# A change to a kernel

A Trainium2 kernel in raw Bass for eight cores. Each change is traced through the code before it is run; then its result is given, and at the end why.

## The inputs

From the reference program:

~~~python
D_MODEL = 1024
BATCH = 4
SEQ = 4096
DEPTH = 1
GRID_W = 64
NA_HEADS = 8
NA_HEAD_DIM = 64
NA_WIDTH = NA_HEADS * NA_HEAD_DIM
NA_WIN_ROWS = 8
NA_WIN_COLS = 16
F_GROUPS = 4
F_GROUP_DIM = 128
F_WIDTH = F_GROUPS * F_GROUP_DIM
MEM_TOKENS = 256
MEM_HEADS = 4
MEM_HEAD_DIM = 128
MEM_WIDTH = MEM_HEADS * MEM_HEAD_DIM
N_BRANCHES = 3
D_FF = 4 * D_MODEL
IN_WIDTH = 3 * NA_WIDTH + F_WIDTH + MEM_WIDTH + N_BRANCHES * D_MODEL
EPS = 1e-6
NEG_INF = -1e30
def setup_inputs(seed: int = 0) -> dict:
    key = jax.random.key(seed)
    ks = jax.random.split(key, 20)
    f32 = jnp.float32
    def w(k, shape, fan_in):
        return jax.random.normal(k, shape, f32) * (fan_in ** -0.5)
    def gain(k, n):
        return 1.0 + 0.02 * jax.random.normal(k, (n,), f32)
    return {
        "x": jax.random.normal(ks[0], (BATCH, SEQ, D_MODEL), f32),
        "mem": jax.random.normal(ks[1], (BATCH, MEM_TOKENS, D_MODEL), f32),
        "norm1_g": gain(ks[2], D_MODEL),
        "w_in": w(ks[3], (D_MODEL, IN_WIDTH), D_MODEL),
        "b_gate": 0.01 * jax.random.normal(ks[4], (N_BRANCHES * D_MODEL,), f32),
        "na_q_g": gain(ks[5], NA_HEAD_DIM),
        "na_k_g": gain(ks[6], NA_HEAD_DIM),
        "na_rpb": 0.1 * jax.random.normal(ks[7], (NA_HEADS, 2 * NA_WIN_ROWS - 1, 2 * NA_WIN_COLS - 1), f32),
        "w_na_o": w(ks[8], (NA_WIDTH, D_MODEL), NA_WIDTH),
        "w_f": w(ks[9], (F_WIDTH, D_MODEL), F_WIDTH),
        "mem_norm_g": gain(ks[10], D_MODEL),
        "w_mem_kv": w(ks[11], (D_MODEL, 2 * MEM_WIDTH), D_MODEL),
        "mem_q_g": gain(ks[12], MEM_HEAD_DIM),
        "mem_k_g": gain(ks[13], MEM_HEAD_DIM),
        "w_mem_o": w(ks[14], (MEM_WIDTH, D_MODEL), MEM_WIDTH),
        "w_out": w(ks[15], (D_MODEL, D_MODEL), D_MODEL),
        "norm2_g": gain(ks[16], D_MODEL),
        "w_ff1": w(ks[17], (D_MODEL, D_FF), D_MODEL),
        "w_ff2": w(ks[18], (D_FF, D_MODEL), D_FF),
    }
~~~

## The kernel

This version passes the check below. Parts that the changes do not touch are left out, as marked.

~~~python
from contextlib import ExitStack
import numpy as np
import ml_dtypes
import concourse.bass as bass
import concourse.mybir as mybir
from concourse.bass_utils import run_bass_kernel_spmd
F32 = mybir.dt.float32
BF16 = mybir.dt.bfloat16
AF = mybir.ActivationFunctionType
ALU = mybir.AluOpType
EPS = 1e-6
NEG = -1e30
D = 1024
# ... lines 14 to 21 left out
V_G1, V_G2, V_GM, V_BG, V_QG, V_KG, V_MQG, V_MKG = 0, 8, 16, 24, 48, 49, 50, 51
NVEC = 64
NBLK = 17
MEM_BLK = 5
def _mixed(*lists):
    return [it for its in zip(*lists) for it in its]
def _tb(kind, tb):
    return [(kind, tb, hp) for hp in range(4)]
# ... lines 30 to 35 left out
NORMED = [i for i, it in enumerate(ITEMS) if it[0] in ("k", "q", "mk")]
UNIT = {i: u for u, i in enumerate(NORMED)}
# ... lines 38 to 52 left out
SB = [0]
for _n in range(64):
    SB.append(SB[-1] + (na_band(_n % 16)[1] + 1) // 2)
SCORE_BANKS, OUT_BANKS = (0, 1, 2, 7), (3, 4)
H0, H1 = slice(0, 64), slice(64, 128)
HT_OFF = 0
R1_OFF = 32768
KT_OFF, VA_OFF, QT_OFF = R1_OFF, R1_OFF + 9216, R1_OFF + 18576
KM_OFF, VM_OFF = R1_OFF + 26768, R1_OFF + 27792
W0 = R1_OFF + 28816
ARENA = W0 + 43008
def build():
# ... lines 65 to 71 left out
    wmq_d = dram("w_mq", [128, 8, 512], F32)
    wg_d = dram("w_gate", [8, 128, 4096], F32)
    w_f = dram("w_f", [512, D], F32)
    w_mem_kv = dram("w_mem_kv", [D, D], F32)
    w_out = dram("w_out", [D, D], F32)
# ... lines 77 to 88 left out
    with st:
        def sb(n, s, d):
            return st.enter_context(nc.sbuf_tensor(n, s, d))
        def sem(n):
            return st.enter_context(nc.semaphore(n))
# ... lines 94 to 99 left out
        vec = sb("vec", [128, NVEC], F32)
# ... lines 101 to 103 left out
        ps = [st.enter_context(nc.psum_tensor("ps%d" % i, [128, 512], F32)) for i in range(8)]
        psb = [p[:].bitcast(BF16) for p in ps]
        ident, blk64, ones, row_dft = cst[:, 0, :], cst[:, 1, :], cst[:, 2, :], cst[:, 3, :]
        HT = reg(HT_OFF, 32768).rearrange("p (k t) -> p k t", k=8)
        KT = reg(KT_OFF, 9216).rearrange("p (h t) -> p h t", h=4)
        Va = reg(VA_OFF, NFR * 520).rearrange("p (f h e) -> p f h e", f=NFR, h=8)
        QT = reg(QT_OFF, 8192).rearrange("p (h t) -> p h t", h=4)
        kmT = reg(KM_OFF, 1024).rearrange("p (h t) -> p h t", h=4)
        vm = reg(VM_OFF, 1024).rearrange("p (c d) -> p c d", c=2)
# ... lines 113 to 127 left out
        nab = [reg(o, 3328).rearrange("p (c q) -> p c q", c=26) for o in (W0 + 26624, W0 + 15616)]
# ... lines 129 to 133 left out
        wmq = reg(QT_OFF, 4096).rearrange("p (k c) -> p k c", k=8)
        mtq = [regf(QT_OFF + 4096 + 1024 * i, 512) for i in range(3)]
        omT = reg(W0 + 8192, 8192).rearrange("p (k t) -> p k t", k=4)
        mqb = [reg(W0 + 24576 + 512 * i, 512) for i in range(2)]
        pt = [reg(W0 + 25600 + 512 * i, 512) for i in range(4)]
        msq = [reg(W0 + 27648 + 512 * i, 512) for i in range(2)]
        mtf = [regf(W0 + 28672 + 1024 * i, 512) for i in range(4)]
        Z = reg(W0 + 16384, 8192).rearrange("p (m t) -> p m t", m=4)
# ... lines 142 to 144 left out
        Wf2 = reg(R1_OFF + 8192, 4096).rearrange("p (m c) -> p m c", m=4)
        wf = reg(R1_OFF + 12288, 4096).rearrange("p (g c) -> p g c", g=4)
        cwf = reg(R1_OFF + 16384, 11 * 128).rearrange("p (n c) -> p n c", n=11)
        wout = reg(R1_OFF + 12288, 8192).rearrange("p (k c) -> p k c", k=8)
        tmpf = [regf(R1_OFF + 20480 + 1024 * i, 512) for i in range(6)]
        mT = upper
        x1 = [regf(W0 + 8192 * ((tb + 3) % 4), 4096).rearrange("p (k t) -> p k t", k=8) for tb in range(4)]
        nsq = [reg(R1_OFF + 8192 + 512 * i, 512) for i in range(4)]
# ... lines 153 to 158 left out
        def h_rows(k, r0, n):
            return HT[:, k, r0 * 64:(r0 + n) * 64]
        d_cst = sem("d_cst")
        d_x = [sem("d_x%d" % i) for i in range(3)]
        d_xa = sem("d_xa")
        d_wqkv = [sem("d_wqkv%d" % i) for i in range(3)]
        d_wkv, d_wu = sem("d_wkv"), sem("d_wu")
        v_vec2, v_one = sem("v_vec2"), sem("v_one")
        a_sq, p_ss, a_ln, a_rs, v_h = sem("a_sq"), sem("p_ss"), sem("a_ln"), sem("a_rs"), sem("v_h")
        p_it, v_it = sem("p_it"), sem("v_it")
        f_sq, f_s, f_ln, f_ex = sem("f_sq"), sem("f_s"), sem("f_ln"), sem("f_ex")
        v_wu, g_qz, v_qz = sem("v_wu"), sem("g_qz"), sem("v_qz")
        d_nab, a_nab = [sem("d_nab%d" % i) for i in range(2)], sem("a_nab")
        p_s, a_e, v_pm, p_o = sem("p_s"), sem("a_e"), sem("v_pm"), sem("p_o")
        v_r, v_on, p_ot, a_ot = sem("v_r"), sem("v_on"), sem("p_ot"), sem("a_ot")
        p_u, v_u, p_x, a_x = sem("p_u"), sem("v_u"), sem("p_x"), sem("a_x")
        d_xo = [sem("d_xo%d" % i) for i in range(4)]
        d_xt, d_tab, p_z, az, vz = sem("d_xt"), sem("d_tab"), sem("p_z"), sem("a_z"), sem("v_z")
        d_wmq, p_mq, v_mq = sem("d_wmq"), sem("p_mq"), sem("v_mq")
# ... lines 178 to 184 stand in the diff
        p_x1, v_x1 = sem("p_x1"), sem("v_x1")
        n_sq, n_s, n_ln, n_rs, v_ht = sem("n_sq"), sem("n_s"), sem("n_ln"), sem("n_rs"), sem("v_ht")
        d_w1, d_w2 = [sem("d_w1_%d" % i) for i in range(2)], [sem("d_w2_%d" % i) for i in range(2)]
# ... lines 188 to 193 stand in the diff
                e.wait_ge(az, 2 * b + (1 if i == 0 else 2))
            else:
                e.wait_ge(vz, 3 * b + i)
        def sync_prog(e):
            e.dma_start(out=cst[:], in_=cst_d).then_inc(d_cst, 16)
            e.dma_start(out=vec[:], in_=vecs_d).then_inc(d_cst, 16)
            e.dma_start(out=xb[0][:, 0:1024], in_=xt_d[0][:, 0:1024]).then_inc(d_xa, 16)
            e.dma_start(out=xb[0][:, 1024:2048], in_=xt_d[0][:, 1024:2048]).then_inc(d_x[0], 16)
            for n in range(1, NBLK):
                if n == 2:
                    e.wait_ge(d_wqkv[2], 16)
                if n >= 3:
                    e.wait_ge(v_h, 8 * (n - 2))
                src = memt_d if n == MEM_BLK else xt_d[h_block(n)]
                e.dma_start(out=xb[n % 3], in_=src).then_inc(d_x[n % 3], 16)
            e.wait_ge(p_it, len(ITEMS))
            e.dma_start(out=ftab, in_=tab_d).then_inc(d_tab, 16)
            for i in range(32):
                e.wait_ge(a_x, i + 1)
# ... lines 213 to 220 left out
            e.dma_start(out=cwf, in_=cwf_d).then_inc(d_cwf, 16)
            def load_x(tb):
                for h in range(2):
                    e.dma_start(out=x1[tb][:, :, h * 256:(h + 1) * 256], in_=xt_d[2 * tb + h].rearrange("p (k t) -> p k t", k=8)).then_inc(d_xr[tb], 16)
            e.wait_ge(v_mo, 16)
# ... lines 226 to 229 left out
            for i in range(32):
                tb, d = i // 8, i % 8
                if d % 2 == 1 and i < 30:
                    e.wait_ge(v_f2, 7 * 32 + i + 1)
                    e.dma_start(out=y[tb, :, d - 1:d + 1, :], in_=x1[tb][:, d - 1:d + 1, :]).then_inc(d_y, 16)
                elif i >= 30:
                    e.wait_ge(v_f2, 7 * 32 + i + 1)
                    e.dma_start(out=y[tb, :, d, :], in_=x1[tb][:, d, :]).then_inc(d_y, 16)
            e.wait_ge(d_y, 17 * 16)
        def gpsimd_prog(e):
# ... lines 240 to 246 left out
            e.wait_ge(p_it, LAST_MEM + 1)
            e.dma_start(out=wuf, in_=wu_d[:, 0:4, :]).then_inc(d_wu, 16)
            e.wait_ge(v_wu, 4)
            e.dma_start(out=wuf, in_=wu_d[:, 4:8, :]).then_inc(d_wu, 16)
            e.wait_ge(v_wu, 8)
            e.dma_start(out=nab[0], in_=nab_d[0]).then_inc(d_nab[0], 16)
            e.wait_ge(p_it, LAST_Q + 1)
            e.memset(qzf[0].bitcast(F32), 0.0).then_inc(g_qz, 1)
            e.wait_ge(p_it, len(ITEMS))
            e.memset(qzf[1].bitcast(F32), 0.0).then_inc(g_qz, 1)
            for hp in range(1, 4):
                if hp == 1:
                    e.wait_ge(v_it, len(ITEMS))
                    e.wait_ge(v_h, 8 * NBLK)
# ... lines 261 to 269 stand in the diff
                e.dma_start(out=wg[dc], in_=wg_d[dc]).then_inc(d_wg[dc], 16)
            for i in range(16):
                e.wait_ge(m_cp, i + 1)
                if i >= 2:
                    e.wait_ge(m_s, i - 1)
                e.tensor_tensor(out=msq[i % 2], in0=mtq[i % 3], in1=mtq[i % 3], op=ALU.mult).then_inc(m_sq, 1)
            e.wait_ge(p_z, 20)
            e.dma_start(out=w1s[0], in_=w1_d[0]).then_inc(d_w1[0], 16)
            e.dma_start(out=w2s[0], in_=w2_d[0]).then_inc(d_w2[0], 16)
            e.wait_ge(p_wf, 8)
            e.dma_start(out=wout, in_=wview(w_out)).then_inc(d_wout, 16)
            for dc in range(2, 8):
                e.wait_ge(p_y, 12 * (dc - 1))
                e.dma_start(out=wg[dc % 2], in_=wg_d[dc]).then_inc(d_wg[dc % 2], 16)
            for grp in range(1, 8):
                s = grp % 2
                if grp == 1:
                    e.wait_ge(p_y, 96)
                    e.wait_ge(d_xr[3], 32)
                else:
                    e.wait_ge(p_f2, 32 * (grp - 1))
                e.dma_start(out=w1s[s], in_=w1_d[grp]).then_inc(d_w1[s], 16)
                e.dma_start(out=w2s[s], in_=w2_d[grp]).then_inc(d_w2[s], 16)
        def wait_bank_read(e, g):
            grp, i = g // 48, g % 48
            if i < 16:
                e.wait_ge(a_rl, 16 * grp + i + 1)
# ... lines 297 to 303 stand in the diff
            def token_sums(n):
                out = ps[7][:, (n % 2) * 256:(n % 2) * 256 + 256]
                if n == 0:
                    e.wait_ge(a_sq, 1)
                else:
                    e.wait_ge(a_sq, n + 2)
                if n >= 1:
                    e.wait_ge(a_ln, n)
                for k in range(8):
                    if n == 0 and k == 4:
                        e.wait_ge(a_sq, 2)
                    ins = e.matmul(out, lhsT=ones, rhs=sq[n % 2][:, k * 256:(k + 1) * 256], start=(k == 0), stop=(k == 7))
                ins.then_inc(p_ss, 1)
            def head_sums(i):
# ... lines 318 to 321 left out
                mat = ones if ITEMS[i][0] == "mk" else blk64
                e.matmul(ps[5 + u % 2][:, :n], lhsT=mat, rhs=hsq[u % 2][:, :n], start=True, stop=True).then_inc(f_s, 1)
            def project(i):
                kind, a, b = it = ITEMS[i]
                n = item_cols(it)
                out = ps[i % 5][:, :n]
# ... lines 328 to 335 left out
                for k in range(8):
                    if i == 0:
                        e.wait_ge(v_h, k + 1)
                    if kind == "v":
                        ins = e.matmul(out, lhsT=h_rows(k, 2 * a, 2), rhs=wqkv[2][:, k, :], start=(k == 0), stop=(k == 7))
                    elif kind == "mk":
                        ins = e.matmul(out, lhsT=wkv[:, k, b * 128:(b + 1) * 128], rhs=hm[:, k, :], start=(k == 0), stop=(k == 7))
                    elif kind == "mv":
                        ins = e.matmul(out, lhsT=hm[:, k, a * 128:(a + 1) * 128], rhs=wkv[:, k, 512:1024], start=(k == 0), stop=(k == 7))
                    else:
                        w = wqkv["qkv".index(kind)][:, k, b * 128:(b + 1) * 128]
                        ins = e.matmul(out, lhsT=w, rhs=h_rows(k, 8 * a, n // 64), start=(k == 0), stop=(k == 7))
                ins.then_inc(p_it, 1)
# ... lines 349 to 357 left out
            def fourier_in(i, half):
                if half == 0 and i >= 2:
                    e.wait_ge(a_x, i - 1)
                for k in range(4 * half, 4 * half + 4):
                    ins = e.matmul(ps[5 + i % 2][:], lhsT=HT[:, k, i:4096:32], rhs=wu[:, k, :], start=(k == 0), stop=(k == 7))
                if half == 1:
                    ins.then_inc(p_u, 1)
            def row_transform(i):
                e.wait_ge(v_u, i + 1)
                e.matmul(ps[5 + i % 2][:], lhsT=row_dft, rhs=Ur[i % 2], start=True, stop=True).then_inc(p_x, 1)
            def scores(n):
                hp, tl = n // 16, n % 16
                b0, nb, voff = na_band(tl)
                if tl == 0:
                    e.wait_ge(v_qz, 2 * hp + 2)
                for j in range(nb):
                    use = SB[n] + j // 2
                    if j % 2 == 0 and use >= 4:
                        e.wait_ge(a_e, use - 3)
                    f = b0 + j
                    ins = e.matmul(ps[SCORE_BANKS[use % 4]][:, (j % 2) * 256:(j % 2) * 256 + 256], lhsT=KT[:, hp, f * 128:(f + 1) * 128],
                                   rhs=qzz[hp % 2][:, tl].rearrange("p h q -> p (h q)"), start=True, stop=True)
                    if j % 2 == 1 or j == nb - 1:
                        ins.then_inc(p_s, 1)
            def outputs(n):
                hp, tl, par = n // 16, n % 16, n % 2
                b0, nb, voff = na_band(tl)
                e.wait_ge(v_pm, n + 1)
                if n >= 2:
                    e.wait_ge(a_ot, n - 1)
                for hh in range(2):
                    for j in range(nb):
                        ins = e.matmul(ps[OUT_BANKS[par]][:, hh * 65:(hh + 1) * 65], lhsT=PTm[n % 3][:, j * 256 + hh * 128:j * 256 + (hh + 1) * 128],
                                       rhs=Va[:, b0 + j, 2 * hp + hh, :], start=(j == 0), stop=(j == nb - 1))
                ins.then_inc(p_o, 1)
            def turn_outputs(n):
                par = n % 2
                e.wait_ge(v_on, n + 1)
# ... lines 396 to 409 stand in the diff
            fourier_in(0, 0)
            fourier_in(0, 1)
            e.wait_ge(v_it, len(ITEMS))
            e.wait_ge(a_ln, NBLK)
            for s in range(68):
                if s < 64:
                    scores(s)
                if 2 <= s < 66:
# ... lines 418 to 441 stand in the diff
                        e.wait_ge(m_ln, u - 1)
                    e.wait_ge(m_sq, u + 1)
                    e.matmul(ps[(2, 7)[u % 2]][:], lhsT=ones, rhs=msq[u % 2], start=True, stop=True).then_inc(m_s, 1)
                if i >= 2:
                    if m >= 1:
                        e.wait_ge(v_mo, m)
# ... lines 448 to 504 stand in the diff
                            else:
                                att = oT if br == 0 else omT
                                ins = e.matmul(py[:], lhsT=wos[s][:, br // 2, k, :], rhs=att[:, k, tsl], start=(k == 0), stop=(k == 3))
                        ins.then_inc(p_y, 1)
            def norm_sums(w):
                tb, d = w // 8, w % 8
                if d == 0 and tb >= 2:
                    e.wait_ge(n_ln, tb - 1)
                elif w == 0:
                    e.wait_ge(a_g, 96)
# ... lines 515 to 521 stand in the diff
                if d == 0:
                    e.wait_ge(v_m, 5 * (29 + tb))
                if w >= 6:
                    e.wait_ge(v_x1, w - 5)
                elif w % 2 == 0:
                    e.wait_ge(a_g, 93 + w // 2)
# ... lines 528 to 534 stand in the diff
            for grp in range(8):
                s = grp % 2
                e.wait_ge(d_w1[s], 16 * (grp // 2 + 1))
                for i in range(16):
                    tb, fc = i // 4, i % 4
                    g = 48 * grp + i
                    if grp == 0:
                        if i % 4 == 0:
                            e.wait_ge(v_ht, 8 * tb + 8)
                        if i < 8:
                            if i in (4, 5):
                                e.wait_ge(n_ln, i - 1)
                            else:
                                e.wait_ge(v_x1, 27 + i if i < 4 else 25 + i)
                    if g >= 8:
                        wait_bank_read(e, g - 8)
                    for k in range(8):
                        ins = e.matmul(ff_bank(g)[:], lhsT=w1s[s][:, k, fc * 128:(fc + 1) * 128], rhs=h2T[:, k, tb * 512:(tb + 1) * 512], start=(k == 0), stop=(k == 7))
                    ins.then_inc(p_f1, 1)
# ... lines 554 to 556 left out
                for i in range(32):
# ... lines 558 to 562 left out
                    for fc in range(4):
                        ins = e.matmul(ff_bank(g)[:], lhsT=w2s[s][:, fc, d * 128:(d + 1) * 128], rhs=aTs[s][:, fc, tb * 512:(tb + 1) * 512], start=(fc == 0), stop=(fc == 3))
                    ins.then_inc(p_f2, 1)
        def scalar_prog(e):
# ... lines 567 to 577 left out
            def token_rstd(n):
# ... lines 579 to 582 left out
                e.activation(out=r, in_=ps[7][:, (n % 2) * 256:(n % 2) * 256 + 256], func=AF.Ln, scale=1.0 / D, bias=EPS).then_inc(a_ln, 1)
                e.wait_ge(a_ln, n + 1)
                e.activation(out=r, in_=r, func=AF.Exp, scale=-0.5).then_inc(a_rs, 1)
            def head_squares(i):
# ... lines 587 to 590 left out
                e.activation(out=hsq[u % 2][:, :n], in_=ps[i % 5][:, :n], func=AF.Square).then_inc(f_sq, 1)
            def head_rstd(i):
# ... lines 593 to 598 left out
                e.activation(out=t, in_=ps[5 + u % 2][:, :n], func=AF.Ln, scale=inv, bias=EPS).then_inc(f_ln, 1)
                e.wait_ge(f_ln, u + 1)
                e.activation(out=t, in_=t, func=AF.Exp, scale=-0.5).then_inc(f_ex, 1)
            token_squares(0)
            token_rstd(0)
            token_squares(1)
            for i in range(len(ITEMS)):
                if i in UNIT:
                    head_squares(i)
                if i - 1 in UNIT:
                    head_rstd(i - 1)
                if i in SUMS_AFTER:
                    n = SUMS_AFTER[i]
                    token_rstd(n)
# ... lines 613 to 622 stand in the diff
                    hp, tl, par = n // 16, n % 16, n % 2
                    e.wait_ge(p_ot, n + 1)
                    e.activation(out=oT[:, hp, tl * 128:(tl + 1) * 128], in_=psb[OUT_BANKS[par]][:, 512:640], func=AF.Copy).then_inc(a_ot, 1)
                if s < 64:
                    n, tl, par = s, s % 16, s % 2
                    b0, nb, voff = na_band(tl)
                    if n >= 2:
                        e.wait_ge(v_pm, n - 1)
                    for bi in range((nb + 1) // 2):
                        use = SB[n] + bi
                        ncol = min(512, (nb - 2 * bi) * 256)
                        e.wait_ge(p_s, use + 1)
                        e.activation(out=PTr[par][:, bi * 512:bi * 512 + ncol], in_=ps[SCORE_BANKS[use % 4]][:, 0:ncol], func=AF.Exp).then_inc(a_e, 1)
                if s % 2 == 1 and s // 2 < 32:
                    i = s // 2
                    e.wait_ge(p_x, i + 1)
# ... lines 639 to 646 stand in the diff
                    if m >= 2:
# ... lines 648 to 654 stand in the diff
                        e.wait_ge(v_mq, u - 1)
                    e.wait_ge(m_s, u + 1)
                    e.activation(out=t1, in_=ps[(2, 7)[u % 2]][:], func=AF.Ln, scale=1.0 / 128, bias=EPS).then_inc(m_ln, 1)
                    e.wait_ge(m_ln, u + 1)
                    e.activation(out=t1, in_=t1, func=AF.Exp, scale=-0.5).then_inc(m_ex, 1)
                if i >= 2:
                    t = mtf[2 + m % 2]
# ... lines 662 to 695 stand in the diff
                tb, d = w // 8, w % 8
                e.wait_ge(v_x1, w + 1)
                if w >= 4:
                    e.wait_ge(n_s, w - 3)
                e.activation(out=nsq[w % 4], in_=x1[tb][:, d, :], func=AF.Square).then_inc(n_sq, 1)
                if d == 3 and tb >= 1:
                    norm_rstd(tb - 1)
            norm_rstd(3)
            for grp in range(8):
                s = grp % 2
                if grp >= 2:
                    e.wait_ge(p_f2, 32 * (grp - 1))
                for i in range(16):
                    tb, fc = i // 4, i % 4
                    n = 16 * grp + i
                    t = tmpf[n % 6]
# ... lines 712 to 717 left out
        def column_copies(op, b, m, bank, np_, kw):
            pr = slice(0, np_ if np_ else 128)
            src = bank[pr, :].rearrange("p (w j) -> p w j", j=16)
            dst = Z[pr, m, :].rearrange("p (w c) -> p w c", c=64)
            if b:
                up = 57 - 8 * b
                for lo in (0, 8):
                    d0 = 8 * b if lo == 0 else up
                    yield op(out=dst[:, :, d0:d0 + 8], in_=src[:, :, lo:lo + 8], **kw)
                return
            yield op(out=dst[:, :, 0:8], in_=src[:, :, 0:8], **kw)
            yield op(out=dst[:, :, 57:64], in_=src[:, :, 8:15], **kw)
            yield op(out=dst[:, :, 32:33], in_=src[:, :, 15:16], **kw)
        def vector_prog(e):
            def token_scale(n):
# ... lines 733 to 735 left out
                for k in range(8):
                    dst = hm[:, k, :] if n == MEM_BLK else HT[:, k, 256 * b:256 * b + 256]
                    e.scalar_tensor_tensor(out=dst, in0=xb[n % 3][:, k * 256:(k + 1) * 256], scalar=vec[:, gcol + k:gcol + k + 1],
                                           in1=rs[n % 2], op0=ALU.mult, op1=ALU.mult).then_inc(v_h, 1)
            def take(i):
                kind, a, b = it = ITEMS[i]
                n = item_cols(it)
                src = ps[i % 5][:, :n]
# ... lines 744 to 747 left out
                if kind == "mv":
                    e.wait_ge(p_it, i + 1)
                    e.tensor_copy(out=vm[:, a, :], in_=src).then_inc(v_it, 1)
# ... lines 751 to 753 left out
                if kind == "mk":
                    dst, gain = kmT[:, b, :], vec[:, V_MKG:V_MKG + 1]
                elif kind == "k":
                    dst, gain = KT[:, b, a * 512:a * 512 + n], vec[:, V_KG:V_KG + 1]
                else:
                    dst, gain = QT[:, b, a * 512:a * 512 + n], vec2[:, 0:1]
                e.scalar_tensor_tensor(out=dst, in0=src, scalar=gain, in1=tf[u % 2][:, :n], op0=ALU.mult, op1=ALU.mult).then_inc(v_it, 1)
            e.memset(Va[:, :, :, 64:65], 1.0).then_inc(v_one, 1)
            e.wait_ge(d_cst, 32)
            e.tensor_scalar(out=vec2[:, 0:1], in0=vec[:, V_QG:V_QG + 1], scalar1=0.125, scalar2=None, op0=ALU.mult).then_inc(v_vec2, 1)
            e.tensor_scalar(out=vec2[:, 1:2], in0=vec[:, V_MQG:V_MQG + 1], scalar1=float(128 ** -0.5), scalar2=None, op0=ALU.mult).then_inc(v_vec2, 1)
            e.wait_ge(v_vec2, 2)
            e.wait_ge(v_one, 1)
            def fold_wu(half):
                e.wait_ge(d_wu, 16 * (half + 1))
                w = wu[:, 4 * half:4 * half + 4, :]
                A, B = wuf[:, :, 0:256], wuf[:, :, 256:512]
                A4, B4 = A.rearrange("p k (g i) -> p k g i", g=4), B.rearrange("p k (g i) -> p k g i", g=4)
                e.tensor_tensor(out=w[:, :, 0:256], in0=A, in1=B, op=ALU.add).then_inc(v_wu, 1)
                e.tensor_tensor(out=w[:, :, 260:512].rearrange("p k (g i) -> p k g i", g=4), in0=A4[:, :, :, 1:64], in1=B4[:, :, :, 1:64], op=ALU.subtract).then_inc(v_wu, 1)
                e.wait_ge(v_wu, 4 * half + 1)
                e.tensor_copy(out=w[:, :, 0:256:64], in_=A[:, :, 0:256:64]).then_inc(v_wu, 1)
                e.tensor_copy(out=w[:, :, 256:260], in_=B[:, :, 0:256:64]).then_inc(v_wu, 1)
            def copy_queries(hp):
                for hh, pr in enumerate((H0, H1)):
                    e.tensor_copy(out=qzz[hp % 2][pr, :, hh, :], in_=QT[pr, hp, :].rearrange("p (t q) -> p t q", t=16)).then_inc(v_qz, 1)
# ... lines 780 to 794 left out
            for s in range(67):
                if s % 2 == 0 and s // 2 < 32:
# ... lines 797 to 799 left out
                        e.wait_ge(p_x, i - 1)
                    e.tensor_copy(out=Ur[i % 2], in_=ps[5 + i % 2][:]).then_inc(v_u, 1)
                if s >= 3:
                    n = s - 3
                    par = n % 2
                    pov = ps[OUT_BANKS[par]][:, 0:130].rearrange("p (h e) -> p h e", h=2)
                    e.wait_ge(p_o, n + 1)
                    e.reciprocal(out=rc[:, 2 * par:2 * par + 2], in_=pov[:, :, 64]).then_inc(v_r, 1)
                    if n >= 2:
                        e.wait_ge(p_ot, n - 1)
                    e.wait_ge(v_r, n + 1)
                    e.tensor_tensor(out=onb[par][:].rearrange("p (h d) -> p h d", h=2), in0=pov[:, :, 0:64],
                                    in1=rc[:, 2 * par:2 * par + 2].unsqueeze(2).to_broadcast([128, 2, 64]), op=ALU.mult).then_inc(v_on, 1)
                if s < 64:
# ... lines 814 to 820 stand in the diff
                    e.tensor_tensor(out=PTm[n % 3][:, 0:nb * 256], in0=PTr[par][:, 0:nb * 256],
                                    in1=nab[hp % 2][:, 2 * voff:2 * (voff + nb), :].rearrange("p c q -> p (c q)"), op=ALU.mult).then_inc(v_pm, 1)
                    if tl == 4 and hp < 3:
                        if hp == 0:
                            e.wait_ge(g_qz, 2)
# ... lines 826 to 844 stand in the diff
                    if u >= 2:
# ... lines 846 to 873 stand in the diff
                e.wait_ge(n_rs, tb + 1)
                e.scalar_tensor_tensor(out=h2T[:, d, tb * 512:(tb + 1) * 512], in0=x1[tb][:, d, :], scalar=vec[:, V_G2 + d:V_G2 + d + 1],
                                       in1=nrs[tb % 2], op0=ALU.mult, op1=ALU.mult).then_inc(v_ht, 1)
            for w in range(32):
                tb, d = w // 8, w % 8
# ... lines 879 to 885 stand in the diff
            for d in range(8):
                normed(3, d)
            for grp in range(8):
                for i in range(32):
                    tb, d = i // 8, i % 8
                    g = 48 * grp + 16 + i
                    e.wait_ge(p_f2, 32 * grp + i + 1)
                    if grp >= 1:
                        e.wait_ge(v_f2, 32 * (grp - 1) + i + 1)
                    e.tensor_tensor(out=x1[tb][:, d, :], in0=ff_bank(g)[:], in1=x1[tb][:, d, :], op=ALU.add).then_inc(v_f2, 1)
        with nc.Block() as block:
            @block.tensor
            def _(e):
                tensor_prog(e)
# ... lines 900 to 983 left out
def _vecs(norm1_g, norm2_g, mem_norm_g, b_gate, na_q_g, na_k_g, mem_q_g, mem_k_g):
# ... lines 985 to 988 left out
    v[:, V_BG:V_BG + 24] = np.asarray(b_gate, np.float32).reshape(24, 128).T
# ... lines 990 to 996 left out
def make_in_maps(x, mem, norm1_g, w_in, b_gate, na_q_g, na_k_g, na_rpb, w_na_o, w_f,
# ... lines 998 to 1004 left out
    for dc in range(8):
        sl = slice(dc * 128, (dc + 1) * 128)
        gates = [_chunks(w_in[:, 2560 + br * 1024:2560 + (br + 1) * 1024])[:, :, sl].reshape(128, 1024) for br in range(3)]
        w_gate[dc] = np.concatenate(gates + [na_o[:, :, sl].reshape(128, 512), mem_o[:, :, sl].reshape(128, 512)], axis=1)
# ... lines 1009 to 1021 left out
    for c in range(8):
        b, hf = c // 2, c % 2
        xg = x[b].reshape(64, 64, 8, 128)[_grid_rows(hf)]
        m = dict(shared, **halves[hf])
# ... lines 1026 to 1030 left out
def kernel(**inputs):
# ... lines 1032 to 1036 left out
    out = np.zeros((4, SEQ, D), np.float32)
    for c in range(8):
        b, hf = c // 2, c % 2
        own = np.asarray(res.results[c]["y"]).transpose(0, 3, 2, 1).reshape(32, 64, D)
        out[b].reshape(64, 64, D)[_grid_rows(hf)[:32]] = own
    return out
~~~

## The check

Each version is built for the chip and then run in the instruction-level simulator with its race detector on. The run must end, and the outputs must be finite and agree with the reference within bounds. A version can fail by a data race, a semaphore race, a deadlock, NaN or inf, wrong values, a read of memory that it has not written, or a refusal by the build. The simulator fills memory that was never written with NaN and refuses most reads of bytes that still belong to an earlier tile.

## Change 1, to the kernel above

~~~diff
--- before.py
+++ after.py
@@ -178,7 +178,7 @@
         m_cp, m_sq, m_s, m_ln, m_ex = sem("m_cp"), sem("m_sq"), sem("m_s"), sem("m_ln"), sem("m_ex")
         p_ms, a_me, p_mo, p_md = sem("p_ms"), sem("a_me"), sem("p_mo"), sem("p_md")
         a_ml, a_mx, v_mo = sem("a_ml"), sem("a_mx"), sem("v_mo")
-        d_wf, d_cwf, p_wf, a_wf = sem("d_wf"), sem("d_cwf"), sem("p_wf"), sem("a_wf")
+        d_wf, d_cwf, p_wf, v_wf = sem("d_wf"), sem("d_cwf"), sem("p_wf"), sem("v_wf")
         d_wg, d_wout = [sem("d_wg%d" % i) for i in range(2)], sem("d_wout")
         p_g, p_y, a_g, v_m = sem("p_g"), sem("p_y"), sem("a_g"), sem("v_m")
         d_xr = [sem("d_xr%d" % i) for i in range(4)]
@@ -188,6 +188,11 @@
         p_f1, a_rl, a_at, p_f2, v_f2, d_y = sem("p_f1"), sem("a_rl"), sem("a_at"), sem("p_f2"), sem("v_f2"), sem("d_y")
         FOLD = {0: [(0, 0), (1, 1)], 1: [(2, 2), (3, 3)], 2: [(0, 4), (1, 5), (2, 6), (3, 7)], 3: [(1, 8), (2, 9), (3, 10)]}
         ZUSE = [(0, 0, "a"), (1, 0, "v"), (2, 64, "v"), (2, 0, "v"), (3, 64, "a")]
+        def z_bank(q):
+            return ps[(q + 5) % 8]
+        BR = (0, 2, 1)
+        def gate_banks(idx):
+            return ps[(2 * idx + 1) % 8], ps[(2 * idx + 2) % 8]
         def z_taken(e, q):
             b, i = q // 5, q % 5
             if ZUSE[i][2] == "a":
@@ -261,9 +266,8 @@
                 else:
                     e.wait_ge(v_pm, 16 * (hp - 1))
                 e.dma_start(out=nab[hp % 2], in_=nab_d[hp]).then_inc(d_nab[hp % 2], 16)
-                if hp == 2:
-                    e.wait_ge(v_qz, 8)
-                    e.dma_start(out=wmq, in_=wmq_d).then_inc(d_wmq, 16)
+            e.wait_ge(v_qz, 8)
+            e.dma_start(out=wmq, in_=wmq_d).then_inc(d_wmq, 16)
             e.wait_ge(p_o, 64)
             e.dma_start(out=wf, in_=w_f.rearrange("(g p) c -> p g c", p=128)).then_inc(d_wf, 16)
             for dc in range(2):
@@ -297,7 +301,11 @@
             else:
                 e.wait_ge(v_f2, 32 * grp + i - 16 + 1)
         def ff_bank(g):
-            return ps[(g + 2) % 8]
+            return ps[(g + 3) % 8]
+        def out_bank(w):
+            return ps[1 + w % 6]
+        def sums_bank(tb):
+            return ps[(7, 0)[tb % 2]]
         def merged_mul(idx):
             return (idx // 3) * 5 + (1, 2, 4)[idx % 3]
         def tensor_prog(e):
@@ -396,14 +404,26 @@
                 e.transpose(out=psb[OUT_BANKS[par]][:, 512:640], in_=onb[par][:], identity=ident).then_inc(p_ot, 1)
             def query_projection(i):
                 h, tb = i // 4, i % 4
-                if i == 0:
-                    e.wait_ge(a_e, SB[64])
+                if i < 2:
+                    e.wait_ge(a_x, 31 + i)
                     e.wait_ge(d_wmq, 16)
-                if i >= 2:
+                else:
                     e.wait_ge(m_cp, i - 1)
                 for k in range(8):
-                    ins = e.matmul(ps[i % 2][:], lhsT=wmq[:, k, h * 128:(h + 1) * 128], rhs=h_rows(k, 8 * tb, 8), start=(k == 0), stop=(k == 7))
+                    ins = e.matmul(ps[5 + i % 2][:], lhsT=wmq[:, k, h * 128:(h + 1) * 128], rhs=h_rows(k, 8 * tb, 8), start=(k == 0), stop=(k == 7))
                 ins.then_inc(p_mq, 1)
+            def fold_wf(q):
+                m, half = q // 2, q % 2
+                if q == 0:
+                    e.wait_ge(d_wf, 16)
+                    e.wait_ge(d_cwf, 16)
+                if q < 2:
+                    e.wait_ge(m_cp, 15 + q)
+                else:
+                    e.wait_ge(v_wf, q - 1)
+                for n, (g, i) in enumerate(FOLD[m]):
+                    ins = e.matmul(ps[5 + q % 2][:], lhsT=cwf[:, i, :], rhs=wf[:, g, half * 512:(half + 1) * 512], start=(n == 0), stop=(n == len(FOLD[m]) - 1))
+                ins.then_inc(p_wf, 1)
             e.wait_ge(f_ln, NU1)
             e.wait_ge(v_h, 8 * NBLK)
             e.wait_ge(v_wu, 8)
@@ -418,24 +438,28 @@
                     outputs(s - 2)
                 if s < 62:
                     fourier_in((s + 2) // 2, s % 2)
-                if s in (64, 65):
-                    query_projection(s - 64)
+                if s in (62, 64):
+                    query_projection((s - 62) // 2)
                 if 3 <= s < 67:
                     turn_outputs(s - 3)
                 if s % 2 == 0 and s // 2 < 32:
                     row_transform(s // 2)
+            e.wait_ge(a_e, SB[64])
             e.wait_ge(a_ot, 64)
             e.wait_ge(a_x, 32)
             for i in range(18):
-                if 2 <= i < 16:
-                    query_projection(i)
                 m, h = i - 2, (i - 2) // 4
                 if i >= 2:
                     e.wait_ge(v_mq, m + 1)
                     if m >= 1:
                         e.wait_ge(a_me, 2 * m)
                     for c in range(2):
-                        e.matmul(ps[3 + c][:], lhsT=kmT[:, h, c * 128:(c + 1) * 128], rhs=mqb[m % 2], start=True, stop=True).then_inc(p_ms, 1)
+                        e.matmul(ps[c][:], lhsT=kmT[:, h, c * 128:(c + 1) * 128], rhs=mqb[m % 2], start=True, stop=True).then_inc(p_ms, 1)
+                if 2 <= i < 16:
+                    query_projection(i)
+                if i >= 16:
+                    for q in (4 * (i - 16), 4 * (i - 16) + 1):
+                        fold_wf(q)
                 if 1 <= i < 17:
                     u = i - 1
                     if u >= 2:
@@ -448,57 +472,58 @@
                         e.wait_ge(a_ml, m)
                     for c in range(2):
                         e.wait_ge(a_me, 2 * m + c + 1)
-                        ins = e.matmul(ps[5][:], lhsT=vm[:, c, h * 128:(h + 1) * 128], rhs=pt[(2 * m + c) % 4], start=(c == 0), stop=(c == 1))
+                        ins = e.matmul(ps[3][:], lhsT=vm[:, c, h * 128:(h + 1) * 128], rhs=pt[(2 * m + c) % 4], start=(c == 0), stop=(c == 1))
                     ins.then_inc(p_mo, 1)
                     for c in range(2):
-                        ins = e.matmul(ps[6][:], lhsT=ones, rhs=pt[(2 * m + c) % 4], start=(c == 0), stop=(c == 1))
+                        ins = e.matmul(ps[4][:], lhsT=ones, rhs=pt[(2 * m + c) % 4], start=(c == 0), stop=(c == 1))
                     ins.then_inc(p_md, 1)
+                if i >= 16:
+                    for q in (4 * (i - 16) + 2, 4 * (i - 16) + 3):
+                        fold_wf(q)
             e.wait_ge(d_tab, 16)
             e.wait_ge(d_xt, 32)
             for q in range(20):
                 b, (m, c0, _) = q // 5, ZUSE[q % 5]
                 if q == 0:
-                    e.wait_ge(m_cp, 16)
+                    e.wait_ge(v_wf, 8)
+                elif q == 2:
                     e.wait_ge(m_ln, 16)
                 elif q == 3:
                     e.wait_ge(a_me, 32)
-                elif q == 5:
+                elif q == 6:
                     e.wait_ge(v_mo, 16)
-                elif q == 6:
+                elif q == 7:
                     e.wait_ge(a_ml, 16)
                 if q >= 8:
                     z_taken(e, q - 8)
-                pos = ps[q % 8][:].rearrange("p (w j) -> p w j", j=16)
+                pos = z_bank(q)[:].rearrange("p (w j) -> p w j", j=16)
                 for jj in range(8):
                     out = pos[:, :, jj:16 - jj:15 - 2 * jj].rearrange("p w h -> p h w")
                     ins = e.matmul(out, lhsT=XT[:, 2 * b + jj // 4, jj % 4, m * 128:(m + 1) * 128],
                                    rhs=ftab[:, 8 * b + jj, c0:c0 + 64].rearrange("p (h w) -> p h w", h=2), start=True, stop=True)
                 ins.then_inc(p_z, 1)
-            e.wait_ge(d_wf, 16)
-            e.wait_ge(d_cwf, 16)
-            for q in range(8):
-                m, half = q // 2, q % 2
-                z_taken(e, 12 + q)
-                for n, (g, i) in enumerate(FOLD[m]):
-                    ins = e.matmul(ps[(12 + q) % 8][:], lhsT=cwf[:, i, :], rhs=wf[:, g, half * 512:(half + 1) * 512], start=(n == 0), stop=(n == len(FOLD[m]) - 1))
-                ins.then_inc(p_wf, 1)
             for dc in range(8):
                 s = dc % 2
                 e.wait_ge(d_wg[s], 16 * (dc // 2 + 1))
                 for tb in range(4):
                     tsl = slice(tb * 512, (tb + 1) * 512)
-                    for br in range(3):
-                        idx = (dc * 4 + tb) * 3 + br
-                        pg, py = ps[2 * idx % 8], ps[(2 * idx + 1) % 8]
+                    for pos, br in enumerate(BR):
+                        idx = (dc * 4 + tb) * 3 + pos
+                        pg, py = gate_banks(idx)
                         if idx >= 4:
                             e.wait_ge(a_g, idx - 3)
                         else:
-                            e.wait_ge(a_wf, 8)
+                            z_taken(e, 12 + 2 * idx)
                         for k in range(8):
                             ins = e.matmul(pg[:], lhsT=gws[s][:, br, k, :], rhs=h_rows(k, 8 * tb, 8), start=(k == 0), stop=(k == 7))
                         ins.then_inc(p_g, 1)
                         if idx >= 4:
                             e.wait_ge(v_m, merged_mul(idx - 4))
+                        else:
+                            z_taken(e, 13 + 2 * idx)
+                        if idx == 2:
+                            z_taken(e, 18)
+                            z_taken(e, 19)
                         for k in range(4):
                             if br == 1:
                                 ins = e.matmul(py[:], lhsT=Wf2[:, k, dc * 128:(dc + 1) * 128], rhs=Z[:, k, tsl], start=(k == 0), stop=(k == 3))
@@ -515,7 +540,7 @@
                 elif w == 8:
                     e.wait_ge(v_m, 160)
                 e.wait_ge(n_sq, w + 1)
-                e.matmul(ps[6 + tb % 2][:], lhsT=ones, rhs=nsq[w % 4], start=(d == 0), stop=(d == 7)).then_inc(n_s, 1)
+                e.matmul(sums_bank(tb)[:], lhsT=ones, rhs=nsq[w % 4], start=(d == 0), stop=(d == 7)).then_inc(n_s, 1)
             e.wait_ge(d_wout, 16)
             for w in range(32):
                 tb, d = w // 8, w % 8
@@ -528,7 +553,7 @@
                 else:
                     e.wait_ge(v_m, merged_mul(92 + w // 2))
                 for k in range(8):
-                    ins = e.matmul(ps[w % 6][:], lhsT=wout[:, k, d * 128:(d + 1) * 128], rhs=mT[:, k, tb * 512:(tb + 1) * 512], start=(k == 0), stop=(k == 7))
+                    ins = e.matmul(out_bank(w)[:], lhsT=wout[:, k, d * 128:(d + 1) * 128], rhs=mT[:, k, tb * 512:(tb + 1) * 512], start=(k == 0), stop=(k == 7))
                 ins.then_inc(p_x1, 1)
                 if w >= 2:
                     norm_sums(w - 2)
@@ -613,10 +638,13 @@
                     if n + 1 < NBLK:
                         token_squares(n + 1)
             head_rstd(len(ITEMS) - 1)
-            def bias_exp(hp):
-                e.wait_ge(d_nab[hp % 2], 16 * (hp // 2 + 1))
-                e.activation(out=nab[hp % 2], in_=nab[hp % 2], func=AF.Exp).then_inc(a_nab, 1)
-            bias_exp(0)
+            def bias_exp(hp, piece):
+                if piece == 0:
+                    e.wait_ge(d_nab[hp % 2], 16 * (hp // 2 + 1))
+                c = slice(*((0, 7), (7, 14), (14, 20), (20, 26))[piece])
+                e.activation(out=nab[hp % 2][:, c, :], in_=nab[hp % 2][:, c, :], func=AF.Exp).then_inc(a_nab, 1)
+            for piece in range(4):
+                bias_exp(0, piece)
             for s in range(68):
                 if s >= 4:
                     n = s - 4
@@ -639,8 +667,8 @@
                     if i >= 4:
                         e.wait_ge(d_xo[i % 4], 32 * (i // 4))
                     e.activation(out=Xr[i % 4], in_=ps[5 + i % 2][:], func=AF.Copy).then_inc(a_x, 1)
-                if s in (8, 28, 44):
-                    bias_exp({8: 1, 28: 2, 44: 3}[s])
+                if s // 16 < 3 and s % 16 >= 12:
+                    bias_exp(s // 16 + 1, s % 16 - 12)
             for i in range(1, 18):
                 m, u = i - 2, i - 1
                 if i >= 2:
@@ -648,7 +676,7 @@
                         e.wait_ge(p_md, m - 1)
                     for c in range(2):
                         e.wait_ge(p_ms, 2 * m + c + 1)
-                        e.activation(out=pt[(2 * m + c) % 4], in_=ps[3 + c][:], func=AF.Exp).then_inc(a_me, 1)
+                        e.activation(out=pt[(2 * m + c) % 4], in_=ps[c][:], func=AF.Exp).then_inc(a_me, 1)
                 if i < 17:
                     t1 = mtf[u % 2]
                     if u >= 2:
@@ -662,34 +690,30 @@
                     if m >= 2:
                         e.wait_ge(v_mo, m - 1)
                     e.wait_ge(p_md, m + 1)
-                    e.activation(out=t, in_=ps[6][:], func=AF.Ln).then_inc(a_ml, 1)
+                    e.activation(out=t, in_=ps[4][:], func=AF.Ln).then_inc(a_ml, 1)
                     e.wait_ge(a_ml, m + 1)
                     e.activation(out=t, in_=t, func=AF.Exp, scale=-1.0).then_inc(a_mx, 1)
             for b in range(4):
                 for i, m in ((0, 0), (4, 3)):
                     q = 5 * b + i
                     e.wait_ge(p_z, q + 1)
-                    for ins in column_copies(e.activation, b, m, ps[q % 8], 0, dict(func=AF.Copy)):
+                    for ins in column_copies(e.activation, b, m, z_bank(q), 0, dict(func=AF.Copy)):
                         pass
                     ins.then_inc(az, 1)
-            for q in range(8):
-                m, half = q // 2, q % 2
-                e.wait_ge(p_wf, q + 1)
-                e.activation(out=Wf2[:, m, half * 512:(half + 1) * 512], in_=ps[(12 + q) % 8][:], func=AF.Copy).then_inc(a_wf, 1)
             for idx in range(96):
-                setn, br = idx // 3, idx % 3
+                setn, pos = idx // 3, idx % 3
                 dc = setn // 4
-                bcol = V_BG + br * 8 + dc
+                bcol = V_BG + BR[pos] * 8 + dc
                 if setn >= 2:
                     e.wait_ge(v_m, 5 * (setn - 1))
                 e.wait_ge(p_g, idx + 1)
-                e.activation(out=tmpf[3 * (setn % 2) + br], in_=ps[2 * idx % 8][:], func=AF.Sigmoid, bias=vec[:, bcol:bcol + 1]).then_inc(a_g, 1)
+                e.activation(out=tmpf[3 * (setn % 2) + pos], in_=gate_banks(idx)[0][:], func=AF.Sigmoid, bias=vec[:, bcol:bcol + 1]).then_inc(a_g, 1)
             def norm_rstd(tb):
                 r = nrs[tb % 2]
                 if tb >= 2:
                     e.wait_ge(v_ht, 8 * (tb - 1))
                 e.wait_ge(n_s, 8 * tb + 8)
-                e.activation(out=r, in_=ps[6 + tb % 2][:], func=AF.Ln, scale=1.0 / D, bias=EPS).then_inc(n_ln, 1)
+                e.activation(out=r, in_=sums_bank(tb)[:], func=AF.Ln, scale=1.0 / D, bias=EPS).then_inc(n_ln, 1)
                 e.wait_ge(n_ln, tb + 1)
                 e.activation(out=r, in_=r, func=AF.Exp, scale=-0.5).then_inc(n_rs, 1)
             for w in range(32):
@@ -814,7 +838,7 @@
                     n, hp, tl, par = s, s // 16, s % 16, s % 2
                     b0, nb, voff = na_band(tl)
                     if tl == 0:
-                        e.wait_ge(a_nab, hp + 1)
+                        e.wait_ge(a_nab, 4 * hp + 4)
                     e.wait_ge(a_e, SB[n + 1])
                     if n >= 3:
                         e.wait_ge(p_o, n - 2)
@@ -826,19 +850,26 @@
                         else:
                             e.wait_ge(p_s, SB[16 * hp])
                         copy_queries(hp + 1)
+            def store_wf(q):
+                m, half = q // 2, q % 2
+                e.wait_ge(p_wf, q + 1)
+                e.tensor_copy(out=Wf2[:, m, half * 512:(half + 1) * 512], in_=ps[5 + q % 2][:]).then_inc(v_wf, 1)
             for i in range(19):
+                if i >= 3:
+                    m = i - 3
+                    h, tb = m // 4, m % 4
+                    e.wait_ge(p_mo, m + 1)
+                    e.wait_ge(a_mx, m + 1)
+                    e.tensor_tensor(out=omT[:, h, tb * 512:(tb + 1) * 512], in0=ps[3][:], in1=mtf[2 + m % 2], op=ALU.mult).then_inc(v_mo, 1)
                 if i < 16:
                     e.wait_ge(p_mq, i + 1)
                     if i >= 3:
                         e.wait_ge(m_sq, i - 2)
                         e.wait_ge(v_mq, i - 2)
-                    e.tensor_copy(out=mtq[i % 3], in_=ps[i % 2][:]).then_inc(m_cp, 1)
-                if i >= 3:
-                    m = i - 3
-                    h, tb = m // 4, m % 4
-                    e.wait_ge(p_mo, m + 1)
-                    e.wait_ge(a_mx, m + 1)
-                    e.tensor_tensor(out=omT[:, h, tb * 512:(tb + 1) * 512], in0=ps[5][:], in1=mtf[2 + m % 2], op=ALU.mult).then_inc(v_mo, 1)
+                    e.tensor_copy(out=mtq[i % 3], in_=ps[5 + i % 2][:]).then_inc(m_cp, 1)
+                if i >= 16:
+                    for q in {16: (0, 1), 17: (4, 5), 18: (6, 7)}[i]:
+                        store_wf(q)
                 if 1 <= i < 17:
                     u = i - 1
                     e.wait_ge(m_ex, u + 1)
@@ -846,28 +877,31 @@
                         e.wait_ge(p_ms, 2 * (u - 1))
                     e.wait_ge(m_cp, u + 1)
                     e.scalar_tensor_tensor(out=mqb[u % 2], in0=mtq[u % 3], scalar=vec2[:, 1:2], in1=mtf[u % 2], op0=ALU.mult, op1=ALU.mult).then_inc(v_mq, 1)
+                if i == 16:
+                    store_wf(2)
+                    store_wf(3)
             for b in range(4):
                 for i, m, np_ in ((1, 1, 0), (2, 2, 0), (3, 2, 4)):
                     q = 5 * b + i
                     e.wait_ge(p_z, q + 1)
                     if i == 3:
                         e.wait_ge(vz, 3 * b + 2)
-                    for ins in column_copies(e.tensor_copy, b, m, ps[q % 8], np_, {}):
+                    for ins in column_copies(e.tensor_copy, b, m, z_bank(q), np_, {}):
                         pass
                     ins.then_inc(vz, 1)
             done = 0
             for idx in range(96):
-                setn, br = idx // 3, idx % 3
+                setn, pos = idx // 3, idx % 3
                 dc, tb = setn // 4, setn % 4
-                acc, sg = tmpf[3 * (setn % 2)], tmpf[3 * (setn % 2) + br]
+                acc, sg = tmpf[3 * (setn % 2)], tmpf[3 * (setn % 2) + pos]
                 e.wait_ge(a_g, idx + 1)
                 e.wait_ge(p_y, idx + 1)
-                e.tensor_tensor(out=sg, in0=sg, in1=ps[(2 * idx + 1) % 8][:], op=ALU.mult).then_inc(v_m, 1)
+                e.tensor_tensor(out=sg, in0=sg, in1=gate_banks(idx)[1][:], op=ALU.mult).then_inc(v_m, 1)
                 done += 1
-                if br == 0:
+                if pos == 0:
                     continue
                 e.wait_ge(v_m, done)
-                dst = acc if br == 1 else mT[:, dc, tb * 512:(tb + 1) * 512]
+                dst = acc if pos == 1 else mT[:, dc, tb * 512:(tb + 1) * 512]
                 e.tensor_tensor(out=dst, in0=acc, in1=sg, op=ALU.add).then_inc(v_m, 1)
                 done += 1
             def normed(tb, d):
@@ -879,7 +913,7 @@
                 if d == 0:
                     e.wait_ge(d_xr[tb], 32)
                 e.wait_ge(p_x1, w + 1)
-                e.tensor_tensor(out=x1[tb][:, d, :], in0=ps[w % 6][:], in1=x1[tb][:, d, :], op=ALU.add).then_inc(v_x1, 1)
+                e.tensor_tensor(out=x1[tb][:, d, :], in0=out_bank(w)[:], in1=x1[tb][:, d, :], op=ALU.add).then_inc(v_x1, 1)
                 if tb >= 1 and d >= 4:
                     normed(tb - 1, 2 * d - 8)
                     normed(tb - 1, 2 * d - 7)
~~~

### Trace

Step 1, the hunks in order.
- Semaphore `a_wf` becomes `v_wf`.
- New maps: `z_bank` is (q+5)%8, `gate_banks` is (2idx+1)%8 and (2idx+2)%8, `BR=(0,2,1)`.
- gpsimd: the `wmq` load moves after the hp loop.
- `ff_bank` shifts to (g+3)%8; `out_bank` is 1+w%6; `sums_bank` is 7 or 0.
- PE: query projections use banks 5/6 and start at s=62 and 64. Memory scores use 0/1, outputs 3, denominators 4. `fold_wf` runs at i=16 and 17. The Z waits and gate order change.
- Scalar: `bias_exp` runs in four pieces; bank names follow; the Wf2 copies are removed.
- Vector: waits `4*hp+4`; `store_wf` is added; the v_mo multiply precedes the m_cp copy; gate positions follow `BR`.

Step 2, `bias_exp`. Slices 0-7, 7-14, 14-20 and 20-26 cover all 26 columns. Pieces run at s=12..15, 28..31 and 44..47, so a_nab reaches 8, 12 and 16 for hp 1, 2 and 3; vector at s=16 waits for 8. Only piece 0 waits on the DMA. Is a later piece unguarded? It follows on the same queue. For hp=2 the load needs `v_pm` 16, met at vector s=15, well before scalar s=28; hp=3 needs 32, before s=44. Vector waited for all four pieces before its multiplies, so the reload cannot overtake a piece.

Step 3, the `wmq` load. It overwrites QT once `v_qz` is 8, and copy_queries(3) runs at vector s=36. The nab load before it needs `v_pm` 32. PE needs d_wmq first at s=62, so there is no cycle.

Step 4, early queries. At s=62 query 0 writes bank 5. Its last user is Fourier item 30, read by scalar at s=61: `e.wait_ge(a_x, 31 + i)` asks 31. Can scalar reach that with PE held? It needs p_x 31 (PE s=60), p_ot 58 (PE s=60) and the scores of 61, all issued. row_transform(31) uses bank 6 and follows at s=62. Query 1 takes bank 6 at s=64 after a_x 32; scalar s=63 needs p_x 32, p_ot 60 and scores 63, all issued earlier on PE. Over all sixteen queries, the rows read are 0..31 of HT.

Step 5, entry to the memory loop. `a_e SB[64]` frees 0, 1, 2 and 7; `a_ot 64` frees 3 and 4, since p_ot follows v_on, so the vector reads are over too. Query i≥2 waits m_cp i-1, the copy of i-2 in the same bank. Scores wait `a_me 2*m`; bank 3 waits `v_mo m`; bank 4 waits `a_ml m`.

Step 6, does the new order deadlock? At PE i=3, scores 1 need v_mq 2 (vector i=2), query 3 needs m_cp 2, and output 1 needs v_mo 1. Vector i=3 begins with v_mo for m=0, needing p_mo 1 from PE i=2 and a_mx 1. It then copies query 3, already issued. A middle trip i=10 has the same offsets.
At PE i=16: scores 14, folds 0 and 1 (m_cp 15, 16, from vector i=15), sums 15, output 14 (v_mo 14, first act of vector i=16), folds 2 and 3 (v_wf 1, 2). Vector i=16 runs v_mo 14, stores 0 and 1, v_mq 16 (m_ex 16, whose sums precede fold 2), then stores 2 and 3.
At PE i=17: scores 15 need v_mq 16, folds 4 and 5 need v_wf 3 and 4, output 15 needs v_mo 15 from the head of vector i=17, folds 6 and 7 need v_wf 5 and 6 from stores 4 and 5. Vector i=18 ends with v_mo 16 and stores 6 and 7. Every wait is met.

Step 7, Wf2 is now written before Z. It spans R1+8192..12288, over the KT tail and Va. PE has finished those reads before p_wf, which vector waits on. Could XT lie there? Its line is left out. XT holds 8·4·512 = 16384 elements; wf already occupies R1+12288 from p_o 64, so a contiguous XT does not fit R1 below it. Own queries and gates read only tokens below 2048, so the upper half of HT, [8, 2048], has exactly that shape. This is an inference, not a printed line. The sync waits before cwf are also left out; the printed order puts cwf ahead of `v_mo 16`, which suggests no tie to the end of the memory phase.
The operands are legal: `tensor_copy` on VectorE reads PSUM and writes SBUF. The Trainium skill's PSUM page forbids two engines in one bank at once. Bank 5/6 reuse is closed by `e.wait_ge(v_wf, q - 1)`.

Step 8, `wout` after p_wf 8 now. It covers wf, cwf and the start of wmq. gpsimd has passed p_z 20 first, and the PE reads precede p_wf 8.

Step 9, Z banks. q=0..7 take 5, 6, 7, 0, 1, 2, 3, 4. v_wf 8 clears 5 and 6; m_ln 16 at q=2 clears 7 and 2; a_me 32 at q=3 clears 0 and 1; v_mo 16 clears 3 at q=6; a_ml 16 clears 4 at q=7. Later q wait for q-8.

Step 10, gates. idx 0..3 take banks 1/2, 3/4, 5/6, 7/0; Z items 12..19 lie in 1, 2, 3, 4, 5, 6, 7, 0, matching `12 + 2 * idx` and 13. Position 2 is br=1, which reads Z; z_taken 18 and 19 demand vz 12 and az 8, all copies. Wf2 is covered by v_wf 8. Bias uses `BR[pos]` and weights use br, so values agree; `br // 2` gives 0 and 1. v_m counts go by position: 1, 2, 4. The tmpf region overlaps mtq, whose readers ended at m_sq 16 and v_mq 16, both awaited by PE before p_g.

Step 11, the tail banks. idx 92..95 end on 1/2, 3/4, 5/6, 7/0. w=0 waits a_g 93 for bank 1, w=1 the product of 92 for bank 2, w=5 that of 94 for bank 6. Sums: bank 7 after a_g 96, bank 0 at w=8 after v_m 160. FF g=0..7 take 3, 4, 5, 6, 7, 0, 1, 2: v_x1 27..30 match w=26..29, n_ln 3 and 4 match 7 and 0, v_x1 31 and 32 match w=30 and 31. From g=8 the read of g-8 is the same bank.

Step 12, removed name. No printed line still uses `a_wf`; left-out lines cannot be judged.

Step 13, weighing. No printed line shows a fault. The riskiest new access is the vector write of Wf2 ahead of the Z stage, closed for KT and Va by `e.wait_ge(p_wf, q + 1)`; the unseen XT address is the remaining doubt. A pass is the forecast.

Verdict before the run: it passes the check (chance of passing: 88 in 100).

### Result

The version passed the check. It also gave the right result on a Trainium2 chip.

## Why change 1 passed

A near version deadlocked:

~~~text
DeadlockException: Deadlock detected!
simulate(): machine quiescent with 5 timeline(s) still parked — deadlock:
  Core 0: PE waits for DVE, DVE waits for ACT, ACT waits for PE.
  Core 0: PE is stuck at I-3095 (EventSemaphore, just before kernel.py:425): v_wf (Sem168) is 0 and must be >= 1. DVE I-11008 (TensorCopy, kernel.py:874) would add 1, but comes 5 instructions after I-11003, where DVE is stuck; 7 more instructions would add to it.
  Core 0: DVE is stuck at I-11003 (EventSemaphore, just before kernel.py:869): m_ex (Sem157) is 15 and must be >= 16. ACT I-8860 (Activation, kernel.py:684) would add 1, but comes 3 instructions after I-8857, where ACT is stuck.
[cut]
~~~

From that version to this one:

~~~diff
--- before.py
+++ after.py
@@ -459,5 +459,5 @@
                     query_projection(i)
                 if i >= 16:
-                    for q in range(4 * (i - 16), 4 * (i - 16) + 4):
+                    for q in (4 * (i - 16), 4 * (i - 16) + 1):
                         fold_wf(q)
                 if 1 <= i < 17:
@@ -478,4 +478,7 @@
                         ins = e.matmul(ps[4][:], lhsT=ones, rhs=pt[(2 * m + c) % 4], start=(c == 0), stop=(c == 1))
                     ins.then_inc(p_md, 1)
+                if i >= 16:
+                    for q in (4 * (i - 16) + 2, 4 * (i - 16) + 3):
+                        fold_wf(q)
             e.wait_ge(d_tab, 16)
             e.wait_ge(d_xt, 32)
@@ -848,4 +851,8 @@
                             e.wait_ge(p_s, SB[16 * hp])
                         copy_queries(hp + 1)
+            def store_wf(q):
+                m, half = q // 2, q % 2
+                e.wait_ge(p_wf, q + 1)
+                e.tensor_copy(out=Wf2[:, m, half * 512:(half + 1) * 512], in_=ps[5 + q % 2][:]).then_inc(v_wf, 1)
             for i in range(19):
                 if i >= 3:
@@ -861,4 +868,7 @@
                         e.wait_ge(v_mq, i - 2)
                     e.tensor_copy(out=mtq[i % 3], in_=ps[5 + i % 2][:]).then_inc(m_cp, 1)
+                if i >= 16:
+                    for q in {16: (0, 1), 17: (4, 5), 18: (6, 7)}[i]:
+                        store_wf(q)
                 if 1 <= i < 17:
                     u = i - 1
@@ -868,9 +878,7 @@
                     e.wait_ge(m_cp, u + 1)
                     e.scalar_tensor_tensor(out=mqb[u % 2], in0=mtq[u % 3], scalar=vec2[:, 1:2], in1=mtf[u % 2], op0=ALU.mult, op1=ALU.mult).then_inc(v_mq, 1)
-                if 16 <= i < 18:
-                    for q in range(4 * (i - 16), 4 * (i - 16) + 4):
-                        m, half = q // 2, q % 2
-                        e.wait_ge(p_wf, q + 1)
-                        e.tensor_copy(out=Wf2[:, m, half * 512:(half + 1) * 512], in_=ps[5 + q % 2][:]).then_inc(v_wf, 1)
+                if i == 16:
+                    store_wf(2)
+                    store_wf(3)
             for b in range(4):
                 for i, m, np_ in ((1, 1, 0), (2, 2, 0), (3, 2, 4)):
~~~

The easiest break is a three-engine cycle at trip 16 of the memory loop. `fold_wf` uses banks 5 and 6 in turn, and `e.wait_ge(v_wf, q - 1)` makes fold 2 wait for VectorE to store fold 0.

In the near version folds 0 to 3 stood before the sums for u=15 in PE's program, while VectorE stored them only after the v_mq multiply, which waits for m_ex 16. The message prints that: PE held at v_wf 0 needing 1, DVE at m_ex 15 needing 16, ACT waiting for PE. ACT's own wait is cut, but the message puts it 3 instructions before the activation that raises m_ex. Counted back through the printed lines (the m_ln wait, the Ln activation), that is `e.wait_ge(m_s, u + 1)` with u=15, and the matmul that raises m_s stands behind fold 2 in PE's program. The rule comes from the code: each engine's waits stand in its program order.

The passing version puts only folds 0 and 1 ahead of the sums. These need m_cp 15 and 16, which are already owed by vector trips 14 and 15. Folds 2 and 3 follow output 14. `{16: (0, 1), 17: (4, 5), 18: (6, 7)}[i]` places stores 0 and 1 ahead of the m_ex wait. By the code, either reordering alone would break this cycle (not run).

The bank renumbering also holds: gates idx 0 to 3 take the banks of Z items 12 to 19, guarded by matching `z_taken` waits.

The trace in hindsight. Step 6 decided it, walking PE and VectorE through trips 16 and 17 and noting that the sums for u=15 precede fold 2. That is the point where the near version hung.

One false detail, in step 6: "m_cp 15, 16, from vector i=15". The copy for query 14, made at vector i=14, raises m_cp to 15; only 16 comes from i=15. The conclusion stands.

Step 7 rested on a guess: XT's address and the sync waits before the cwf load are not printed. Step 12 could not see left-out uses of `a_wf`. The pass settles for the simulator that neither breaks this version, and the chip run separately gave the right result; neither shows XT's address.

To carry over. When work that ping-pongs two banks through another engine is moved into a pipelined loop, walk each engine's last trips in program order. Check that no bank-reuse wait stands ahead of an instruction which the freeing engine itself, directly or through a third engine, waits for before it frees that bank.
